# A change to a kernel

A Trainium2 kernel in Tile. Each change is traced through the code before it is run; then its result is given, and at the end why.

## The inputs

From the reference program:

~~~python
D_MODEL = 1024
BATCH = 1
SEQ = 2048
DEPTH = 2
N_MIXERS = 2
EPS = 1e-6
GLA_HEADS = 4
GLA_DK = D_MODEL // 2
GLA_DV = D_MODEL
GLA_HEAD_DK = GLA_DK // GLA_HEADS
GLA_HEAD_DV = GLA_DV // GLA_HEADS
GLA_GATE_RANK = 16
GLA_GATE_TAU = 16.0
GLA_CHUNK = 64
GLA_IN = 2 * GLA_DK + 2 * GLA_DV + GLA_GATE_RANK
CONV_E = D_MODEL
CONV_K = 31
CONV_IN = 3 * CONV_E
N_GLA_LAYERS = (DEPTH + 1) // 2
N_CONV_LAYERS = DEPTH // 2
kernel_name = 'hybrid_gla_conformer_gated'
_drawn_inputs = setup_inputs
def setup_inputs(seed: int = 0) -> dict:
    key = jax.random.key(seed)
    ks = jax.random.split(key, 16)
    f32 = jnp.float32
    nrm = lambda k, shape, s: jax.random.normal(k, shape, f32) * s
    return {
        'x': nrm(ks[0], (BATCH, SEQ, D_MODEL), 1.0),
        'norm_w': 1.0 + nrm(ks[1], (DEPTH, D_MODEL), 0.02),
        'final_norm_w': 1.0 + nrm(ks[2], (D_MODEL,), 0.02),
        'gla_w_in': nrm(ks[3], (N_GLA_LAYERS, D_MODEL, GLA_IN), D_MODEL ** -0.5),
        'gla_w_g2': nrm(ks[4], (N_GLA_LAYERS, GLA_GATE_RANK, GLA_DK), GLA_GATE_RANK ** -0.5),
        'gla_b_g': nrm(ks[5], (N_GLA_LAYERS, GLA_DK), 0.02),
        'gla_gn_w': 1.0 + nrm(ks[6], (N_GLA_LAYERS, GLA_DV), 0.02),
        'gla_w_out': nrm(ks[7], (N_GLA_LAYERS, GLA_DV, D_MODEL), GLA_DV ** -0.5),
        'conv_w_in': nrm(ks[8], (N_CONV_LAYERS, D_MODEL, CONV_IN), D_MODEL ** -0.5),
        'conv_dw_w': nrm(ks[9], (N_CONV_LAYERS, CONV_K, CONV_E), CONV_K ** -0.5),
        'conv_dw_b': nrm(ks[10], (N_CONV_LAYERS, CONV_E), 0.02),
        'conv_ln_w': 1.0 + nrm(ks[11], (N_CONV_LAYERS, CONV_E), 0.02),
        'conv_ln_b': nrm(ks[12], (N_CONV_LAYERS, CONV_E), 0.02),
        'conv_w_out': nrm(ks[13], (N_CONV_LAYERS, CONV_E, D_MODEL), CONV_E ** -0.5),
    }
def setup_inputs(seed=0):
    import zlib
    import numpy as np
    out = dict(_drawn_inputs(seed))
    spreads = {}
    factors = {'final_norm_w': 2.785,
     'gla_b_g': 8.0,
     'gla_gn_w': 5.079,
     'conv_dw_b': 5.21,
     'conv_ln_w': 8.0,
     'conv_ln_b': 8.0}
    for name, (base, spread) in spreads.items():
        noise = np.random.default_rng([zlib.crc32(name.encode()), seed]).standard_normal(out[name].shape)
        drawn = base * np.exp(spread * noise) if base else spread * noise
        out[name] = __import__('jax').numpy.asarray(drawn.astype(out[name].dtype))
    for name, factor in factors.items():
        out[name] = (out[name] * factor).astype(out[name].dtype)
    return out
~~~

## The kernel

This version passes the check below.

~~~python
from contextlib import ExitStack
import concourse.bass as bass
import concourse.tile as tile
from concourse import mybir
from concourse._compat import with_exitstack
F32 = mybir.dt.float32
F32R = mybir.dt.float32r
I32 = mybir.dt.int32
AF = mybir.ActivationFunctionType
ALU = mybir.AluOpType
P = 128
D = 1024
T = 2048
TH = 1024
NB = 512
KT = D // P
HEADS = 4
CK = 64
EPS = 1e-6
TAU = 16.0
DK = 128
DV = 256
TAPS = 31
HALO = 15
SIDE = 4
C_NW1, C_NW2, C_FW, C_BG, C_GN, C_DWB, C_LNW, C_LNB, C_DWE, C_DWO = (
    0, 8, 16, 24, 28, 36, 44, 52, 60, 188)
C_COLS = 308
@with_exitstack
def kernel_body(
    ctx: ExitStack,
    tc: tile.TileContext,
    xT: bass.AP,
    wall: bass.AP,
    wg: bass.AP,
    wg2: bass.AP,
    cst: bass.AP,
    ident_d: bass.AP,
    masks_d: bass.AP,
    out: bass.AP,
):
    nc = tc.nc
    act, dve, pool, pe, sp = nc.scalar, nc.vector, nc.gpsimd, nc.tensor, nc.sync
    x1d = tc.dram_tile((D, T), F32, name="x1_scratch")
    gd = tc.dram_tile((2, D, TH), F32, name="g_scratch")
    szd = tc.dram_tile((2, D, TH), F32, name="sz_scratch")
    yd = tc.dram_tile((D, TH), F32, name="y_scratch")
    const = ctx.enter_context(tc.tile_pool(name="const", bufs=1))
    actp = ctx.enter_context(tc.tile_pool(name="actp", bufs=16))
    wp = ctx.enter_context(tc.tile_pool(name="wp", bufs=2))
    small = ctx.enter_context(tc.tile_pool(name="small", bufs=4))
    ps_mm = ctx.enter_context(tc.tile_pool(name="ps_mm", bufs=3, space=bass.MemoryType.PSUM))
    ps_b = ctx.enter_context(tc.tile_pool(name="ps_b", bufs=2, space=bass.MemoryType.PSUM))
    ps_m = ctx.enter_context(tc.tile_pool(name="ps_m", bufs=3, space=bass.MemoryType.PSUM))
    def mm_bank():
        return ps_mm.tile([P, NB], F32, name="mm")
    def b_bank():
        return ps_b.tile([P, NB], F32, name="pb")
    def m_bank():
        return ps_m.tile([P, NB], F32, name="pm")
    def cc(base, j, n=1):
        return C[:, base + j:base + j + n]
    C = const.tile([P, C_COLS], F32, name="C")
    sp.dma_start(out=C, in_=cst)
    ident = const.tile([P, P], F32, name="ident")
    ones = const.tile([P, P], F32, name="ones")
    pool.memset(ones, 1.0)
    mhalf = const.tile([P, 8], F32, name="mhalf")
    pool.memset(mhalf, -0.5)
    rt = const.tile([P, 16], F32, name="rt")
    r2 = const.tile([P, 16], F32, name="r2")
    e2 = const.tile([P, 16], F32, name="e2")
    halo = const.tile([P, KT, 2, HALO], F32, name="halo")
    pool.memset(halo, 0.0)
    bcar = const.tile([P, KT], F32, name="bcar")
    pool.tensor_copy(bcar, cc(C_DWB, 0, 8))
    dwb2 = const.tile([P, KT], F32, name="dwb2")
    dwc = const.tile([P, KT, 16], F32, name="dwc")
    U = [("u", j) for j in range(8)]
    Z = [("z", j) for j in range(4)]
    SCHED = [U[:3] + Z[:1] + U[3:5] + Z[1:2] + U[5:7] + Z[2:3] + U[7:] + Z[3:]] * 2
    order = list(range(0, 16)) * 2
    for sched in SCHED:
        order += [16 + j if s == "u" else 24 + j for s, j in sched]
    order += list(range(28, 32)) * 4
    wstate = {"next": 0, "ready": []}
    def load_unit():
        i = wstate["next"]
        if i >= len(order):
            return
        wstate["next"] = i + 1
        u = order[i]
        wh = wp.tile([P, KT, 256], F32R, name="wh")
        wl = wp.tile([P, KT, 256], F32R, name="wl")
        for s in range(2):
            ks = slice(4 * s, 4 * s + 4)
            raw = wp.tile([P, 4, 256], F32, name="wr")
            sp.dma_start(out=raw, in_=wall[u].rearrange("p (k c) -> p k c", c=256)[:, ks, :])
            act.activation(wh[:, ks, :], raw, AF.Copy)
            pool.tensor_tensor(wl[:, ks, :], raw, wh[:, ks, :].bitcast(F32), ALU.subtract)
        wstate["ready"].append((u, wh, wl))
    def next_unit(expect):
        while len(wstate["ready"]) < 2 and wstate["next"] < len(order):
            load_unit()
        u, wh, wl = wstate["ready"].pop(0)
        assert u == expect, (u, expect)
        return wh, wl
    def mm3(ps, terms):
        n = len(terms)
        i = 0
        for sh, sl, mh, ml in terms:
            for s, m in ((sh, mh), (sh, ml), (sl, mh)):
                pe.matmul(ps, s, m, start=(i == 0), stop=(i == 3 * n - 1))
                i += 1
    def proj_f(ps, w, c0, a):
        wh, wl = w
        mm3(ps, [(wh[:, k, c0:c0 + P], wl[:, k, c0:c0 + P], a[k][0], a[k][1]) for k in range(KT)])
    def proj_t(ps, w, a, j):
        wh, wl = w
        s = slice(j * P, (j + 1) * P)
        mm3(ps, [(a[k][0][:, s], a[k][1][:, s], wh[:, k, :], wl[:, k, :]) for k in range(KT)])
    def act_pair():
        return (actp.tile([P, NB], F32R, name="ah"), actp.tile([P, NB], F32R, name="al"))
    def inv_rms(acc, v4, r4, scale=1.0 / D):
        ps = m_bank()
        for j in range(4):
            pe.matmul(ps[:, j:j + 1], acc[:, j * P:(j + 1) * P], ones[:, 0:1], start=True, stop=True)
        dve.tensor_scalar(v4, ps[:, 0:4], scale, EPS, ALU.mult, ALU.add)
        pool.tensor_tensor(r4, v4, mhalf[:, 0:4], ALU.pow)
    def broadcast(r4, pl, tag):
        dg = pl.tile([P, 4, P], F32, name=tag)
        dve.tensor_tensor(
            dg, ident[:, None, :].to_broadcast([P, 4, P]),
            r4[:, :, None].to_broadcast([P, 4, P]), ALU.mult)
        ps = m_bank()
        pe.matmul(ps, ones, dg.rearrange("p a b -> p (a b)"), start=True, stop=True)
        return ps
    def accumulate(acc, sq, first):
        if not first:
            pool.tensor_tensor(acc, acc, sq, ALU.add)
    l1 = ExitStack()
    s2 = l1.enter_context(tc.tile_pool(name="s2", bufs=24))
    l1p = l1.enter_context(tc.tile_pool(name="l1p", bufs=1))
    l1c = l1.enter_context(tc.tile_pool(name="l1c", bufs=1))
    def t2():
        return s2.tile([P, NB], F32, name="t2")
    S = [l1c.tile([P, DV], F32, name=f"S{h}") for h in range(HEADS)]
    wgs = l1c.tile([P, KT, P], F32R, name="wgs")
    g2t = l1c.tile([96, HEADS * DK], F32R, name="g2t")
    wgr = l1c.tile([P, KT, 16], F32, name="wgr")
    g2r = l1c.tile([96, HEADS * DK], F32, name="g2r")
    masks = l1c.tile([P, 192], I32, name="masks")
    scanm = l1c.tile([P, NB], F32, name="scanm")
    pool.memset(scanm, 1.0)
    pool.memset(scanm.rearrange("p (a c) -> p a c", c=CK)[:, :, 0:1], 0.0)
    sT = [l1c.tile([P, P], F32, name=f"sT{i}") for i in range(3)]
    for t in sT:
        pool.memset(t, 0.0)
    def load_small():
        sp.dma_start(out=wgr, in_=wg)
        wgv = wgs.rearrange("p k (r s j) -> p k r s j", r=4, s=2)
        for r in range(4):
            act.activation(wgv[:, :, r, 0, :], wgr, AF.Copy)
        for r in range(4):
            dve.tensor_tensor(wgv[:, :, r, 1, :], wgr, wgv[:, :, r, 0, :].bitcast(F32), ALU.subtract)
    def load_small2():
        sp.dma_start(out=ident, in_=ident_d)
        sp.dma_start(out=g2r, in_=wg2)
        sp.dma_start(out=masks, in_=masks_d)
        act.activation(g2t, g2r, AF.Copy)
        dve.tensor_tensor(g2t[64:96], g2r[64:96], g2t[64:96].bitcast(F32), ALU.subtract)
        pool.tensor_tensor(dwb2, cc(C_DWB, 0, 8), cc(C_DWB, 0, 8), ALU.add)
        dwe = cc(C_DWE, 0, 128).rearrange("p (k m) -> p k m", m=16)
        dwo = cc(C_DWO, 0, 120).rearrange("p (k m) -> p k m", m=15)
        pool.tensor_tensor(dwc[:, :, 1:16], dwe[:, :, 1:16], dwo, ALU.add)
        pool.tensor_copy(dwc[:, :, 0:1], dwe[:, :, 0:1])
    def prep_x(hf):
        a, acc = [[], []], []
        for b in range(2):
            t0 = hf * TH + b * NB
            sa = l1p.tile([P, NB], F32, name="acc", bufs=2)
            for k in range(KT):
                hi, lo = act_pair()
                raw = t2()
                sp.dma_start(out=raw, in_=xT[k * P:(k + 1) * P, t0:t0 + NB])
                sq = sa if k == 0 else t2()
                act.activation(hi, raw, AF.Copy, scale=cc(C_NW1, k))
                act.activation(sq, raw, AF.Square)
                accumulate(sa, sq, k == 0)
                dve.scalar_tensor_tensor(lo, raw, cc(C_NW1, k), hi.bitcast(F32), ALU.mult, ALU.subtract)
                a[b].append((hi, lo))
            acc.append(sa)
        return a, acc
    def gate_low(hf, a, acc):
        g3s = []
        for b in range(2):
            q = hf * 8 + b * 4
            v4, r4 = small.tile([P, 4], F32, name="v4"), rt[:, q:q + 4]
            inv_rms(acc[b], v4, r4)
            pool.tensor_tensor(r2[:, q:q + 4], r4, r4, ALU.mult)
            dve.tensor_scalar(e2[:, q:q + 4], v4, EPS * DK, None, ALU.mult)
            rb = broadcast(r4, s2, "t2")
            rbs = t2()
            act.activation(rbs[0:96], rb[0:96], AF.Copy)
            ps = mm_bank()
            n = 0
            for k in range(KT):
                for m in a[b][k]:
                    pe.matmul(ps, wgs[:, k, :], m, start=(n == 0), stop=(n == 15))
                    n += 1
            gv = t2()
            dve.tensor_tensor(gv[0:96], ps[0:96], rbs[0:96], ALU.mult)
            g3 = l1p.tile([96, NB], F32R, name="g3", bufs=2)
            act.activation(g3, gv[0:96], AF.Copy)
            dve.tensor_tensor(g3[32:64], gv[32:64], g3[32:64].bitcast(F32), ALU.subtract)
            g3s.append(g3)
        return g3s
    def gate(h, g3):
        ps = m_bank()
        pe.matmul(ps, g2t[:, h * DK:(h + 1) * DK], g3, start=True, stop=True)
        ab, mn, bb, E = t2(), t2(), t2(), t2()
        act.activation(ab, ps, AF.Abs, bias=cc(C_BG, h))
        dve.tensor_scalar(mn, ps, cc(C_BG, h), 0.0, ALU.add, ALU.min)
        act.activation(ab, ab, AF.Exp, scale=-1.0)
        act.activation(ab, ab, AF.Ln, bias=1.0)
        pool.tensor_tensor(mn, mn, ab, ALU.subtract)
        dve.tensor_tensor_scan(bb, scanm, mn, 0.0, ALU.mult, ALU.add)
        act.activation(E, bb, AF.Exp, scale=1.0 / TAU)
        act.activation(bb, bb, AF.Exp, scale=-1.0 / TAU)
        return E, bb
    def qk(h, w, a_b, EE):
        E, Ei = EE
        Ev = E.rearrange("p (i s c) -> p i s c", s=2, c=CK)
        q_ps = mm_bank()
        proj_f(q_ps, w, 0, a_b)
        Q = l1p.tile([P, 4, 3, CK], F32, name="Q", bufs=3)
        dve.tensor_tensor(Q[:, :, 0:3:2, :], q_ps.rearrange("p (i s c) -> p i s c", s=2, c=CK), Ev, ALU.mult)
        dve.tensor_tensor(
            Q[:, :, 1, :], Q[:, :, 2, :], Ev[:, :, 0, CK - 1:CK].to_broadcast([P, 4, CK]), ALU.mult)
        k_ps = mm_bank()
        proj_f(k_ps, w, P, a_b)
        ki, kd = t2(), t2()
        dve.tensor_tensor(ki, k_ps, Ei, ALU.mult)
        kiv = ki.rearrange("p (i s c) -> p i s c", s=2, c=CK)
        kdv = kd.rearrange("p (i s c) -> p i s c", s=2, c=CK)
        eA = Ev[:, :, 0, CK - 1:CK].to_broadcast([P, 4, CK])
        eB = Ev[:, :, 1, CK - 1:CK].to_broadcast([P, 4, CK])
        pool.tensor_tensor(kdv[:, :, 0, :], kiv[:, :, 0, :], eA, ALU.mult)
        pool.tensor_tensor(kdv[:, :, 0, :], kdv[:, :, 0, :], eB, ALU.mult)
        pool.tensor_tensor(kdv[:, :, 1, :], kiv[:, :, 1, :], eB, ALU.mult)
        dec = l1p.tile([P, 4], F32, name="dec", bufs=4)
        pool.tensor_tensor(dec, Ev[:, :, 0, CK - 1], Ev[:, :, 1, CK - 1], ALU.mult)
        kt_ps = m_bank()
        for j in range(4):
            pe.transpose(kt_ps[:, j * P:(j + 1) * P], kd[:, j * P:(j + 1) * P], ident)
        kT = t2()
        act.activation(kT, kt_ps, AF.Copy)
        return Q, ki, kT, dec
    cnt = [0]
    late = []
    def run_late(n):
        while len(late) > n:
            late.pop(0)()
    def core(hf, h, i, v, sz, qkb, sink):
        Q, ki, kT, dec = qkb
        j = i % 4
        js = slice(j * P, (j + 1) * P)
        first = hf == 0 and i == 0
        st = sT[cnt[0] % 3]
        cnt[0] += 1
        def scores():
            s_ps = m_bank()
            pe.matmul(s_ps[:, 0:192], ki[:, js], Q[:, j].rearrange("p s c -> p (s c)"), start=True, stop=True)
            dve.copy_predicated(st[0:CK, :], masks[0:CK, 0:P], s_ps[0:CK, 0:P])
            dve.copy_predicated(st[CK:P, CK:P], masks[CK:P, P:P + CK], s_ps[CK:P, P:P + CK])
        def mix():
            o_ps = b_bank()[:, 0:DV]
            if not first:
                pe.matmul(o_ps, Q[:, j, 0:2].rearrange("p s c -> p (s c)"), S[h], start=True, stop=False)
            pe.matmul(o_ps, st, v, start=first, stop=True)
            if not (hf == 1 and i == 7):
                kv = b_bank()[:, 0:DV]
                pe.matmul(kv, kT[:, js], v, start=True, stop=True)
                if first:
                    dve.tensor_copy(S[h], kv)
                else:
                    dve.scalar_tensor_tensor(S[h], S[h], dec[:, j:j + 1], kv, ALU.mult, ALU.add)
            g = l1p.tile([P, DV], F32, name="g", bufs=3)
            ss = small.tile([P, 1], F32, name="ss")
            act.activation(g, o_ps, AF.Square, scale=1.0 / 16.0, accum_out=ss)
            pool.tensor_tensor(ss, ss, e2[:, hf * 8 + i:hf * 8 + i + 1], ALU.add)
            pool.tensor_tensor(ss, ss, mhalf[:, 0:1], ALU.pow)
            dve.scalar_tensor_tensor(g, o_ps, ss, sz, ALU.mult, ALU.mult)
            sink["g", i] = g
        def turn():
            g = sink.pop(("g", i))
            if i % 2 == 0:
                sink["t"] = m_bank()
            gt = sink["t"]
            for c in range(2):
                o = c * 256 + (i % 2) * P
                pe.transpose(gt[:, o:o + P], g[:, c * P:(c + 1) * P], ident)
            if i % 2 == 1:
                st = t2()
                for c in range(2):
                    cs = slice(c * 256, (c + 1) * 256)
                    act.activation(st[:, cs], gt[:, cs], AF.Copy, scale=cc(C_GN, 2 * h + c))
                if h < HEADS - 1:
                    for c in range(2):
                        r0 = (2 * h + c) * P
                        sp.dma_start(
                            out=gd[hf, r0:r0 + P, (i - 1) * P:(i + 1) * P],
                            in_=st[:, c * 256:(c + 1) * 256])
                else:
                    sink["stage"].append(st)
        return scores, mix, turn
    def head(hf, h, a, EEs, g3s, stage):
        base = 3 * h
        w = next_unit(base)
        qkb = []
        for b in range(2):
            run_late(1 if b == 0 else 0)
            qkb.append(qk(h, w, a[b], EEs[b]))
        run_late(0)
        w = next_unit(base + 1)
        vs = []
        nxt = []
        for i in range(8):
            ps = mm_bank()[:, 0:DV]
            proj_t(ps, w, a[i // 4], i % 4)
            v = l1p.tile([P, DV], F32, name="v", bufs=10)
            act.activation(v, ps, AF.Copy, scale=r2[:, hf * 8 + i:hf * 8 + i + 1])
            vs.append(v)
            if h < HEADS - 1 and i in (1, 3):
                nxt.append(gate(h + 1, g3s[i // 2]))
        w = next_unit(base + 2)
        sink = {"stage": stage}
        todo = []
        for i in range(8):
            ps = mm_bank()[:, 0:DV]
            proj_t(ps, w, a[i // 4], i % 4)
            sz = l1p.tile([P, DV], F32, name="sz", bufs=4)
            act.activation(sz, ps, AF.Silu, scale=rt[:, hf * 8 + i:hf * 8 + i + 1])
            todo.append(core(hf, h, i, vs[i], sz, qkb[i // 4], sink))
            todo[i][0]()
            if i >= 1:
                todo[i - 1][1]()
            if i >= 2:
                todo[i - 2][2]()
        late.extend([todo[7][1], todo[6][2], todo[7][2]])
        return nxt
    def out1(hf, stage):
        a = [[], []]
        for b in range(2):
            for k in range(KT):
                hi, lo = act_pair()
                if k < 6:
                    raw = t2()
                    sp.dma_start(out=raw, in_=gd[hf, k * P:(k + 1) * P, b * NB:(b + 1) * NB])
                    act.activation(hi, raw, AF.Copy)
                    dve.tensor_tensor(lo, raw, hi.bitcast(F32), ALU.subtract)
                else:
                    for s in range(2):
                        src = stage[b * 2 + s][:, (k - 6) * 256:(k - 5) * 256]
                        ds = slice(s * 256, (s + 1) * 256)
                        act.activation(hi[:, ds], src, AF.Copy)
                        dve.tensor_tensor(lo[:, ds], src, hi[:, ds].bitcast(F32), ALU.subtract)
                a[b].append((hi, lo))
        accs = [l1p.tile([P, NB], F32, name="acc", bufs=2) for _ in range(2)]
        for u in range(4):
            w = next_unit(12 + u)
            for b in range(2):
                t0 = hf * TH + b * NB
                for c in range(2):
                    ch = 2 * u + c
                    xr = t2()
                    sp.dma_start(out=xr, in_=xT[ch * P:(ch + 1) * P, t0:t0 + NB])
                    ps = mm_bank()
                    proj_f(ps, w, c * P, a[b])
                    dve.tensor_tensor(xr, ps, xr, ALU.add)
                    sp.dma_start(out=x1d[ch * P:(ch + 1) * P, t0:t0 + NB], in_=xr)
                    sq = accs[b] if ch == 0 else t2()
                    act.activation(sq, xr, AF.Square)
                    accumulate(accs[b], sq, ch == 0)
        for b in range(2):
            v4 = small.tile([P, 4], F32, name="v4")
            q = hf * 8 + b * 4
            inv_rms(accs[b], v4, rt[:, q:q + 4])
    load_small()
    for hf in range(2):
        if hf == 0:
            load_unit()
        a, acc = prep_x(hf)
        if hf == 0:
            load_small2()
        g3s = gate_low(hf, a, acc)
        stage = []
        EEs = [gate(0, g3s[b]) for b in range(2)]
        for h in range(HEADS):
            EEs = head(hf, h, a, EEs, g3s, stage)
        run_late(0)
        out1(hf, stage)
    l1.close()
    l2 = ctx
    s2 = l2.enter_context(tc.tile_pool(name="s2b", bufs=11))
    l2p = l2.enter_context(tc.tile_pool(name="l2p", bufs=1))
    def t2():
        return s2.tile([P, NB], F32, name="t2")
    def acc_tile():
        return l2p.tile([P, NB], F32, name="acc", bufs=3)
    def d_tile():
        return l2p.tile([P, NB], F32, name="d", bufs=24)
    bg = []
    credit = [0.0]
    def pump(pe_us, dve_us):
        credit[0] += pe_us - dve_us
        while bg and credit[0] > 0:
            cost, fn = bg.pop(0)
            credit[0] -= cost
            fn()
        if not bg:
            credit[0] = min(credit[0], 0.0)
    def drain(n):
        while len(bg) > n:
            bg.pop(0)[1]()
    def conv(hf, c, u, dst, S1):
        st = {}
        ue, uo = u[:, 0, :], u[:, 1, :]
        def begin():
            s = l2p.tile([P, HALO + NB], F32, name="s", bufs=1)
            pool.tensor_tensor(s, ue, uo, ALU.add)
            st["s"] = s
            pool.tensor_copy(st["B"][:, 0:1], bcar[:, c:c + 1])
        def tap(which, m):
            if which == "A":
                return ue[:, m:m + NB], cc(C_DWE, c * 16 + m)
            if which == "B":
                return uo[:, 1 + m:1 + m + NB], cc(C_DWO, c * 15 + m)
            return st["s"][:, m:m + NB], dwc[:, c, m:m + 1]
        def side(which):
            def fn():
                st[which] = l2p.tile([P, NB + 1], F32, name="conv" + which, bufs=2)
                acc = st["p" + which] = st[which][:, 1:NB + 1]
                for m in range(SIDE):
                    src, w = tap(which, m)
                    p = acc if m == 0 else t2()
                    if m == 0 and which == "B":
                        act.activation(p, src, AF.Identity, scale=w, bias=cc(C_DWB, c))
                    else:
                        act.activation(p, src, AF.Copy, scale=w)
                    if m > 0:
                        pool.tensor_tensor(acc, acc, p, ALU.add)
            return fn
        def chain(which, m0, m1, n):
            def fn():
                first = 0 if which == "C" else SIDE
                if m0 == first:
                    st["ps"] = b_bank()
                ps = st["ps"]
                for m in range(m0, m1):
                    src, w = tap(which, m)
                    dstm = ps
                    if m == n - 1 and which != "C":
                        dstm = st["p" + which]
                    if m > first:
                        dve.scalar_tensor_tensor(dstm, src, w, ps, ALU.mult, ALU.add)
                    elif which == "C":
                        dve.scalar_tensor_tensor(dstm, src, w, st["pA"], ALU.mult, ALU.subtract)
                    else:
                        dve.scalar_tensor_tensor(dstm, src, w, st["p" + which], ALU.mult, ALU.add)
            return fn
        def even():
            d = d_tile()
            pool.tensor_tensor(d, st["pA"], st["B"][:, 0:NB], ALU.add)
            dst[0].append(d)
            pool.tensor_copy(bcar[:, c:c + 1], st["B"][:, NB:NB + 1])
        def odd():
            d = d_tile()
            dve.scalar_tensor_tensor(
                d, st["ps"], dwb2[:, c:c + 1], st["B"][:, 1:NB + 1], ALU.add, ALU.subtract)
            dst[1].append(d)
        def sums():
            for p in range(2):
                if c == 0:
                    continue
                if c == 1:
                    t = acc_tile()
                    pool.tensor_tensor(t, dst[p][0], dst[p][1], ALU.add)
                    S1.append(t)
                else:
                    pool.tensor_tensor(S1[p], S1[p], dst[p][c], ALU.add)
        items = []
        for which, n in (("A", 16), ("B", 15), ("C", 16)):
            m0 = 0 if which == "C" else SIDE
            while m0 < n:
                m1 = min(n, m0 + 4)
                items.append((0.6 * (m1 - m0), chain(which, m0, m1, n)))
                m0 = m1
            if which == "B":
                items.append((0.0, even))
        items.append((0.7, odd))
        items.append((0.0, sums))
        for fn in (side("A"), side("B"), begin):
            fn()
        return items
    def layernorm(hf, dst, S1, y_out):
        st = {"rb": [None, None]}
        def mean(p):
            def fn():
                ps = m_bank()
                pe.matmul(ps, ones, S1[p], start=True, stop=True)
                mu = t2()
                act.activation(mu, ps, AF.Copy, scale=-1.0 / D)
                st[("mu", p)] = mu
            return fn
        def centre(p, k):
            def fn():
                d = dst[p][k]
                eng = pool if (k % 2 == 0) else dve
                eng.tensor_tensor(d, d, st[("mu", p)], ALU.add)
                if k == 0:
                    sq = st[("S2", p)] = S1[p]
                else:
                    sq = t2()
                act.activation(sq, d, AF.Square)
                accumulate(st[("S2", p)], sq, k == 0)
            return fn
        def scale(p):
            def fn():
                v4, r4 = small.tile([P, 4], F32, name="v4"), small.tile([P, 4], F32, name="r4")
                inv_rms(st[("S2", p)], v4, r4)
                ps = broadcast(r4, s2, "t2")
                rb = t2()
                act.activation(rb, ps, AF.Copy)
                st[("rb", p)] = rb
            return fn
        def norm(k):
            def fn():
                sil = [t2(), t2()]
                for p in range(2):
                    d = dst[p][k]
                    dve.tensor_tensor(d, d, st[("rb", p)], ALU.mult)
                    for b in range(2):
                        act.activation(
                            sil[b].rearrange("p (t s) -> p t s", s=2)[:, :, p], d[:, b * 256:(b + 1) * 256],
                            AF.Silu, scale=cc(C_LNW, k), bias=cc(C_LNB, k))
                for b in range(2):
                    z = t2()
                    sp.dma_start(out=z, in_=szd[hf, k * P:(k + 1) * P, b * NB:(b + 1) * NB])
                    pool.tensor_tensor(z, z, sil[b], ALU.mult)
                    y_out(k, b, z)
            return fn
        items = []
        for p in range(2):
            items.append((0.0, mean(p)))
        for k in range(KT):
            for p in range(2):
                items.append((0.6 if k % 2 else 0.0, centre(p, k)))
        for p in range(2):
            items.append((0.7, scale(p)))
        for k in range(KT):
            items.append((1.2, norm(k)))
        return items
    def split(src):
        hi, lo = act_pair()
        act.activation(hi, src, AF.Copy)
        dve.tensor_tensor(lo, src, hi.bitcast(F32), ALU.subtract)
        return hi, lo
    def prep_x1(hf):
        a = [[], []]
        for b in range(2):
            t0 = hf * TH + b * NB
            q = hf * 8 + b * 4
            ps = broadcast(rt[:, q:q + 4], s2, "t2")
            rb = t2()
            act.activation(rb, ps, AF.Copy)
            for k in range(KT):
                xr = t2()
                sp.dma_start(out=xr, in_=x1d[k * P:(k + 1) * P, t0:t0 + NB])
                dve.scalar_tensor_tensor(xr, xr, cc(C_NW2, k), rb, ALU.mult, ALU.mult)
                a[b].append(split(xr))
        return a
    def in2(hf, sched, y_out):
        a = prep_x1(hf)
        dst, S1 = [[], []], []
        for kind, j in sched:
            if kind == "u":
                w = next_unit(16 + j)
                u = l2p.tile([P, 2, HALO + NB], F32, name="u", bufs=3)
                pool.tensor_copy(u[:, :, 0:HALO], halo[:, j])
                for b in range(2):
                    g_ps = mm_bank()
                    proj_f(g_ps, w, P, a[b])
                    sg = t2()
                    act.activation(sg, g_ps, AF.Sigmoid)
                    pump(5.2, 0.0)
                    a_ps = mm_bank()
                    proj_f(a_ps, w, 0, a[b])
                    o = HALO + b * 256
                    dve.tensor_tensor(
                        u[:, :, o:o + 256].rearrange("p s t -> p t s"),
                        a_ps.rearrange("p (t s) -> p t s", s=2),
                        sg.rearrange("p (t s) -> p t s", s=2), ALU.mult)
                    pump(5.2, 0.65)
                if hf == 0:
                    pool.tensor_copy(halo[:, j], u[:, :, NB:NB + HALO])
                bg.extend(conv(hf, j, u, dst, S1))
                if j == KT - 1:
                    bg.extend(layernorm(hf, dst, S1, y_out))
            else:
                w = next_unit(24 + j)
                for b in range(2):
                    for c in range(2):
                        ch = 2 * j + c
                        ps = mm_bank()
                        proj_f(ps, w, c * P, a[b])
                        z = t2()
                        act.activation(z, ps, AF.Silu)
                        sp.dma_start(out=szd[hf, ch * P:(ch + 1) * P, b * NB:(b + 1) * NB], in_=z)
                        pump(5.2, 0.0)
    def out2(hf, a):
        for b in range(2):
            t0 = hf * TH + b * NB
            xs = []
            acc = acc_tile()
            for u in range(4):
                w = next_unit(28 + u)
                for c in range(2):
                    ch = 2 * u + c
                    xr = d_tile()
                    sp.dma_start(out=xr, in_=x1d[ch * P:(ch + 1) * P, t0:t0 + NB])
                    ps = mm_bank()
                    proj_f(ps, w, c * P, a[b])
                    dve.tensor_tensor(xr, ps, xr, ALU.add)
                    sq = acc if ch == 0 else t2()
                    act.activation(sq, xr, AF.Square)
                    accumulate(acc, sq, ch == 0)
                    xs.append(xr)
                    pump(5.2, 0.6)
            v4, r4 = small.tile([P, 4], F32, name="v4"), small.tile([P, 4], F32, name="r4")
            inv_rms(acc, v4, r4)
            rb = broadcast(r4, s2, "t2")
            for k in range(KT):
                dve.scalar_tensor_tensor(xs[k], xs[k], cc(C_FW, k), rb, ALU.mult, ALU.mult)
                sp.dma_start(out=out[k * P:(k + 1) * P, t0:t0 + NB], in_=xs[k])
            pump(0.0, 4.8)
    spilled = []
    def y_spill(k, b, z):
        spilled.append((k, b))
        sp.dma_start(out=yd[k * P:(k + 1) * P, b * NB:(b + 1) * NB], in_=z)
    yb = [[], []]
    def y_keep(k, b, z):
        yb[b].append(split(z))
    in2(0, SCHED[0], y_spill)
    in2(1, SCHED[1], y_keep)
    while len(spilled) < 2 * KT:
        bg.pop(0)[1]()
    a = [[], []]
    for b in range(2):
        for k in range(KT):
            raw = t2()
            sp.dma_start(out=raw, in_=yd[k * P:(k + 1) * P, b * NB:(b + 1) * NB])
            a[b].append(split(raw))
    out2(0, a)
    drain(0)
    out2(1, yb)
def _launch(arrays, outs, body):
    import numpy as np
    import concourse.bacc as bacc
    from concourse.bass_utils import run_bass_kernel_spmd
    nc = bacc.Bacc("TRN2", target_bir_lowering=False, num_devices=1)
    args = []
    feed = {}
    for name, a in arrays.items():
        a = np.ascontiguousarray(a)
        feed[f"in_{name}_dram"] = a
        args.append(nc.dram_tensor(f"in_{name}_dram", a.shape, mybir.dt.from_np(a.dtype), kind="ExternalInput").ap())
    for i, shape in enumerate(outs):
        args.append(nc.dram_tensor(f"out_{i}_dram", shape, F32, kind="ExternalOutput").ap())
    with tile.TileContext(nc, schedule_with_timeline_sim=True) as tc:
        body(tc, *args)
    r = run_bass_kernel_spmd(nc, [feed], core_ids=[0])
    return [r.results[0][f"out_{i}_dram"] for i in range(len(outs))]
def kernel(x, norm_w, final_norm_w, gla_w_in, gla_w_g2, gla_b_g, gla_gn_w, gla_w_out,
           conv_w_in, conv_dw_w, conv_dw_b, conv_ln_w, conv_ln_b, conv_w_out):
    import numpy as np
    w1, wo1 = np.asarray(gla_w_in)[0], np.asarray(gla_w_out)[0]
    w2, wo2 = np.asarray(conv_w_in)[0], np.asarray(conv_w_out)[0]
    units = []
    for h in range(HEADS):
        units.append(np.concatenate([w1[:, h * 128:(h + 1) * 128], w1[:, 512 + h * 128:512 + (h + 1) * 128]], 1))
        units.append(w1[:, 1024 + h * 256:1024 + (h + 1) * 256])
        units.append(w1[:, 2048 + h * 256:2048 + (h + 1) * 256])
    units += [wo1[:, j * 256:(j + 1) * 256] for j in range(4)]
    for c in range(8):
        units.append(np.concatenate([w2[:, c * 128:(c + 1) * 128], w2[:, 1024 + c * 128:1024 + (c + 1) * 128]], 1))
    units += [w2[:, 2048 + j * 256:2048 + (j + 1) * 256] for j in range(4)]
    units += [wo2[:, j * 256:(j + 1) * 256] for j in range(4)]
    wall = np.stack([u.reshape(KT, P, 256).transpose(1, 0, 2).reshape(P, KT * 256) for u in units])
    def cols(v):
        return np.asarray(v).reshape(-1, P).T
    dw = np.asarray(conv_dw_w)[0].T.reshape(KT, P, TAPS).transpose(1, 0, 2)
    cst = np.concatenate([
        cols(np.asarray(norm_w)[0]), cols(np.asarray(norm_w)[1]), cols(final_norm_w),
        cols(np.asarray(gla_b_g)[0]), cols(np.asarray(gla_gn_w)[0]), cols(np.asarray(conv_dw_b)[0]),
        cols(np.asarray(conv_ln_w)[0]), cols(np.asarray(conv_ln_b)[0]),
        dw[:, :, 0::2].reshape(P, KT * 16), dw[:, :, 1::2].reshape(P, KT * 15)], 1)
    tri = (np.arange(CK)[:, None] <= np.arange(CK)[None, :]).astype(np.int32)
    masks = np.concatenate([np.tile(tri, (2, 1)), np.ones((P, CK), np.int32), np.tile(tri, (2, 1))], 1)
    arrays = {
        "xT": np.asarray(x)[0].T,
        "wall": wall,
        "wg": w1[:, 3072:].reshape(KT, P, 16).transpose(1, 0, 2),
        "wg2": np.tile(np.asarray(gla_w_g2)[0], (6, 1)),
        "cst": cst,
        "ident": np.eye(P, dtype=np.float32),
        "masks": masks,
    }
    (o,) = _launch(arrays, [(D, T)], kernel_body)
    return np.ascontiguousarray(o.T)[None]
~~~

## The check

Each version is built for the chip and then run in the instruction-level simulator with its race detector on. The run must end, and the outputs must be finite and agree with the reference within bounds. A version can fail by a data race, a semaphore race, a deadlock, NaN or inf, wrong values, a read of memory that it has not written, or a refusal by the build. The simulator fills memory that was never written with NaN and refuses most reads of bytes that still belong to an earlier tile. Tile gives a tile its slot at its first write; tiles of one tag take their slots in the order in which the code first writes them, while other ready work may be reordered; a deadlock over slots is found when the kernel is built.

## Change 1, to the kernel above

~~~diff
--- before.py
+++ after.py
@@ -23,6 +23,7 @@
 TAPS = 31
 HALO = 15
 SIDE = 4
+PRIO = 300
 C_NW1, C_NW2, C_FW, C_BG, C_GN, C_DWB, C_LNW, C_LNB, C_DWE, C_DWO = (
     0, 8, 16, 24, 28, 36, 44, 52, 60, 188)
 C_COLS = 308
@@ -100,8 +101,9 @@
             pool.tensor_tensor(wl[:, ks, :], raw, wh[:, ks, :].bitcast(F32), ALU.subtract)
         wstate["ready"].append((u, wh, wl))
     def next_unit(expect):
-        while len(wstate["ready"]) < 2 and wstate["next"] < len(order):
-            load_unit()
+        with tc.high_priority(offset=PRIO):
+            while len(wstate["ready"]) < 2 and wstate["next"] < len(order):
+                load_unit()
         u, wh, wl = wstate["ready"].pop(0)
         assert u == expect, (u, expect)
         return wh, wl
@@ -128,18 +130,37 @@
         dve.tensor_scalar(v4, ps[:, 0:4], scale, EPS, ALU.mult, ALU.add)
         pool.tensor_tensor(r4, v4, mhalf[:, 0:4], ALU.pow)
     def broadcast(r4, pl, tag):
-        dg = pl.tile([P, 4, P], F32, name=tag)
+        dg = pl.tile([P, NB], F32, name=tag, **({"bufs": 4} if tag == "b2" else {}))
         dve.tensor_tensor(
-            dg, ident[:, None, :].to_broadcast([P, 4, P]),
+            dg.rearrange("p (a b) -> p a b", b=P), ident[:, None, :].to_broadcast([P, 4, P]),
             r4[:, :, None].to_broadcast([P, 4, P]), ALU.mult)
         ps = m_bank()
-        pe.matmul(ps, ones, dg.rearrange("p a b -> p (a b)"), start=True, stop=True)
+        pe.matmul(ps, ones, dg, start=True, stop=True)
         return ps
+    def factor(q, pl, tag, dst):
+        ps = broadcast(rt[:, q:q + 4], pl, tag)
+        act.activation(dst, ps, AF.Copy)
+        return dst
+    def split(src):
+        hi, lo = act_pair()
+        act.activation(hi, src, AF.Copy)
+        dve.tensor_tensor(lo, src, hi.bitcast(F32), ALU.subtract)
+        return hi, lo
+    def prep_x1(hf, rbs, temp):
+        a = [[], []]
+        for b in range(2):
+            t0 = hf * TH + b * NB
+            for k in range(KT):
+                xr = temp()
+                sp.dma_start(out=xr, in_=x1d[k * P:(k + 1) * P, t0:t0 + NB])
+                dve.scalar_tensor_tensor(xr, xr, cc(C_NW2, k), rbs[b], ALU.mult, ALU.mult)
+                a[b].append(split(xr))
+        return a
     def accumulate(acc, sq, first):
         if not first:
             pool.tensor_tensor(acc, acc, sq, ALU.add)
     l1 = ExitStack()
-    s2 = l1.enter_context(tc.tile_pool(name="s2", bufs=24))
+    s2 = l1.enter_context(tc.tile_pool(name="s2", bufs=22))
     l1p = l1.enter_context(tc.tile_pool(name="l1p", bufs=1))
     l1c = l1.enter_context(tc.tile_pool(name="l1c", bufs=1))
     def t2():
@@ -400,29 +421,35 @@
             EEs = head(hf, h, a, EEs, g3s, stage)
         run_late(0)
         out1(hf, stage)
+    a = prep_x1(0, [factor(4 * b, s2, "t2", t2()) for b in range(2)], t2)
     l1.close()
     l2 = ctx
-    s2 = l2.enter_context(tc.tile_pool(name="s2b", bufs=11))
-    l2p = l2.enter_context(tc.tile_pool(name="l2p", bufs=1))
+    s2 = l2.enter_context(tc.tile_pool(name="s2b", bufs=4, reuse_waits="tile"))
+    l2p = l2.enter_context(tc.tile_pool(name="l2p", bufs=1, reuse_waits="tile"))
     def t2():
         return s2.tile([P, NB], F32, name="t2")
+    def b2():
+        return l2p.tile([P, NB], F32, name="b2", bufs=4)
     def acc_tile():
-        return l2p.tile([P, NB], F32, name="acc", bufs=3)
+        return l2p.tile([P, NB], F32, name="acc", bufs=4)
     def d_tile():
         return l2p.tile([P, NB], F32, name="d", bufs=24)
-    bg = []
+    bg, bg2 = [], []
     credit = [0.0]
+    def bg_step():
+        cost = 0.0
+        for q in (bg, bg2):
+            if q:
+                c, fn = q.pop(0)
+                cost += c
+                fn()
+        return cost
     def pump(pe_us, dve_us):
         credit[0] += pe_us - dve_us
-        while bg and credit[0] > 0:
-            cost, fn = bg.pop(0)
-            credit[0] -= cost
-            fn()
+        while bg or bg2:
+            credit[0] -= bg_step()
         if not bg:
             credit[0] = min(credit[0], 0.0)
-    def drain(n):
-        while len(bg) > n:
-            bg.pop(0)[1]()
     def conv(hf, c, u, dst, S1):
         st = {}
         ue, uo = u[:, 0, :], u[:, 1, :]
@@ -443,7 +470,7 @@
                 acc = st["p" + which] = st[which][:, 1:NB + 1]
                 for m in range(SIDE):
                     src, w = tap(which, m)
-                    p = acc if m == 0 else t2()
+                    p = acc if m == 0 else l2p.tile([P, NB], F32, name="prod", bufs=2)
                     if m == 0 and which == "B":
                         act.activation(p, src, AF.Identity, scale=w, bias=cc(C_DWB, c))
                     else:
@@ -509,34 +536,36 @@
             def fn():
                 ps = m_bank()
                 pe.matmul(ps, ones, S1[p], start=True, stop=True)
-                mu = t2()
+                mu = b2()
                 act.activation(mu, ps, AF.Copy, scale=-1.0 / D)
                 st[("mu", p)] = mu
             return fn
         def centre(p, k):
             def fn():
                 d = dst[p][k]
-                eng = pool if (k % 2 == 0) else dve
+                eng = pool if (k % 2 == 0 and hf == 0) else dve
                 eng.tensor_tensor(d, d, st[("mu", p)], ALU.add)
                 if k == 0:
                     sq = st[("S2", p)] = S1[p]
                 else:
-                    sq = t2()
+                    sq = b2()
                 act.activation(sq, d, AF.Square)
-                accumulate(st[("S2", p)], sq, k == 0)
+                if k > 0:
+                    add = dve if (k % 2 == 0 or (hf == 1 and k > 4)) else pool
+                    add.tensor_tensor(st[("S2", p)], st[("S2", p)], sq, ALU.add)
             return fn
         def scale(p):
             def fn():
                 v4, r4 = small.tile([P, 4], F32, name="v4"), small.tile([P, 4], F32, name="r4")
                 inv_rms(st[("S2", p)], v4, r4)
-                ps = broadcast(r4, s2, "t2")
-                rb = t2()
+                ps = broadcast(r4, l2p, "b2")
+                rb = b2()
                 act.activation(rb, ps, AF.Copy)
                 st[("rb", p)] = rb
             return fn
         def norm(k):
             def fn():
-                sil = [t2(), t2()]
+                sil = [b2(), b2()]
                 for p in range(2):
                     d = dst[p][k]
                     dve.tensor_tensor(d, d, st[("rb", p)], ALU.mult)
@@ -545,9 +574,9 @@
                             sil[b].rearrange("p (t s) -> p t s", s=2)[:, :, p], d[:, b * 256:(b + 1) * 256],
                             AF.Silu, scale=cc(C_LNW, k), bias=cc(C_LNB, k))
                 for b in range(2):
-                    z = t2()
+                    z = b2()
                     sp.dma_start(out=z, in_=szd[hf, k * P:(k + 1) * P, b * NB:(b + 1) * NB])
-                    pool.tensor_tensor(z, z, sil[b], ALU.mult)
+                    (pool if hf == 0 or b == 1 else dve).tensor_tensor(z, z, sil[b], ALU.mult)
                     y_out(k, b, z)
             return fn
         items = []
@@ -561,61 +590,46 @@
         for k in range(KT):
             items.append((1.2, norm(k)))
         return items
-    def split(src):
-        hi, lo = act_pair()
-        act.activation(hi, src, AF.Copy)
-        dve.tensor_tensor(lo, src, hi.bitcast(F32), ALU.subtract)
-        return hi, lo
-    def prep_x1(hf):
-        a = [[], []]
-        for b in range(2):
-            t0 = hf * TH + b * NB
-            q = hf * 8 + b * 4
-            ps = broadcast(rt[:, q:q + 4], s2, "t2")
-            rb = t2()
-            act.activation(rb, ps, AF.Copy)
-            for k in range(KT):
-                xr = t2()
-                sp.dma_start(out=xr, in_=x1d[k * P:(k + 1) * P, t0:t0 + NB])
-                dve.scalar_tensor_tensor(xr, xr, cc(C_NW2, k), rb, ALU.mult, ALU.mult)
-                a[b].append(split(xr))
-        return a
-    def in2(hf, sched, y_out):
-        a = prep_x1(hf)
+    def in2(hf, sched, a, y_out):
         dst, S1 = [[], []], []
-        for kind, j in sched:
+        for n, (kind, j) in enumerate(sched):
+            if hf == 0 and n == len(sched) - 2:
+                for b in range(2):
+                    rbs.append(factor(8 + 4 * b, l2p, "b2", acc_tile()))
             if kind == "u":
                 w = next_unit(16 + j)
                 u = l2p.tile([P, 2, HALO + NB], F32, name="u", bufs=3)
                 pool.tensor_copy(u[:, :, 0:HALO], halo[:, j])
                 for b in range(2):
-                    g_ps = mm_bank()
-                    proj_f(g_ps, w, P, a[b])
-                    sg = t2()
-                    act.activation(sg, g_ps, AF.Sigmoid)
-                    pump(5.2, 0.0)
-                    a_ps = mm_bank()
-                    proj_f(a_ps, w, 0, a[b])
-                    o = HALO + b * 256
-                    dve.tensor_tensor(
-                        u[:, :, o:o + 256].rearrange("p s t -> p t s"),
-                        a_ps.rearrange("p (t s) -> p t s", s=2),
-                        sg.rearrange("p (t s) -> p t s", s=2), ALU.mult)
-                    pump(5.2, 0.65)
+                    with tc.high_priority(offset=PRIO):
+                        g_ps = mm_bank()
+                        proj_f(g_ps, w, P, a[b])
+                        sg = t2()
+                        act.activation(sg, g_ps, AF.Sigmoid)
+                        a_ps = mm_bank()
+                        proj_f(a_ps, w, 0, a[b])
+                        o = HALO + b * 256
+                        dve.tensor_tensor(
+                            u[:, :, o:o + 256].rearrange("p s t -> p t s"),
+                            a_ps.rearrange("p (t s) -> p t s", s=2),
+                            sg.rearrange("p (t s) -> p t s", s=2), ALU.mult)
+                    pump(10.4, 0.65)
                 if hf == 0:
                     pool.tensor_copy(halo[:, j], u[:, :, NB:NB + HALO])
                 bg.extend(conv(hf, j, u, dst, S1))
                 if j == KT - 1:
-                    bg.extend(layernorm(hf, dst, S1, y_out))
+                    q = bg2 if hf == 0 else bg
+                    bg.append((0.0, lambda: q.extend(layernorm(hf, dst, S1, y_out))))
             else:
                 w = next_unit(24 + j)
                 for b in range(2):
                     for c in range(2):
                         ch = 2 * j + c
-                        ps = mm_bank()
-                        proj_f(ps, w, c * P, a[b])
-                        z = t2()
-                        act.activation(z, ps, AF.Silu)
+                        with tc.high_priority(offset=PRIO):
+                            ps = mm_bank()
+                            proj_f(ps, w, c * P, a[b])
+                            z = t2()
+                            act.activation(z, ps, AF.Silu)
                         sp.dma_start(out=szd[hf, ch * P:(ch + 1) * P, b * NB:(b + 1) * NB], in_=z)
                         pump(5.2, 0.0)
     def out2(hf, a):
@@ -627,11 +641,12 @@
                 w = next_unit(28 + u)
                 for c in range(2):
                     ch = 2 * u + c
-                    xr = d_tile()
-                    sp.dma_start(out=xr, in_=x1d[ch * P:(ch + 1) * P, t0:t0 + NB])
-                    ps = mm_bank()
-                    proj_f(ps, w, c * P, a[b])
-                    dve.tensor_tensor(xr, ps, xr, ALU.add)
+                    with tc.high_priority(offset=PRIO):
+                        xr = d_tile()
+                        sp.dma_start(out=xr, in_=x1d[ch * P:(ch + 1) * P, t0:t0 + NB])
+                        ps = mm_bank()
+                        proj_f(ps, w, c * P, a[b])
+                        dve.tensor_tensor(xr, ps, xr, ALU.add)
                     sq = acc if ch == 0 else t2()
                     act.activation(sq, xr, AF.Square)
                     accumulate(acc, sq, ch == 0)
@@ -649,12 +664,15 @@
         spilled.append((k, b))
         sp.dma_start(out=yd[k * P:(k + 1) * P, b * NB:(b + 1) * NB], in_=z)
     yb = [[], []]
+    rbs = []
     def y_keep(k, b, z):
         yb[b].append(split(z))
-    in2(0, SCHED[0], y_spill)
-    in2(1, SCHED[1], y_keep)
+    in2(0, SCHED[0], a, y_spill)
+    with tc.high_priority(offset=PRIO):
+        a = prep_x1(1, rbs, t2)
+    in2(1, SCHED[1], a, y_keep)
     while len(spilled) < 2 * KT:
-        bg.pop(0)[1]()
+        bg_step()
     a = [[], []]
     for b in range(2):
         for k in range(KT):
@@ -662,7 +680,8 @@
             sp.dma_start(out=raw, in_=yd[k * P:(k + 1) * P, b * NB:(b + 1) * NB])
             a[b].append(split(raw))
     out2(0, a)
-    drain(0)
+    while bg:
+        bg_step()
     out2(1, yb)
 def _launch(arrays, outs, body):
     import numpy as np
~~~

### Trace

1. Hunks in order.
- `PRIO`; `next_unit` loads weights (tags `wh`, `wl`, `wr`) at high priority.
- `broadcast` takes a flat `[P, NB]` tile under a tag, with `bufs` 4 for `b2`. `factor` is new; `split` and `prep_x1` move up.
- `s2` goes from 24 to 22 slots; `prep_x1(0, ...)` now runs before `l1.close()`.
- `s2b` goes from 11 to 4 slots. Tag `b2` has 4, `acc` goes from 3 to 4, `prod` has 2. Both pools take `reuse_waits="tile"`.
- `bg` is joined by `bg2` and `bg_step`; `pump` loses its credit test and `drain` is gone.
- The layernorm takes `b2` tiles and moves some work between pool and dve.
- `in2` takes `a`; `rbs` lives in `acc` tiles; pumps are merged; layernorm items are queued by a lambda.
- `out2` gets high priority. The main sequence calls `prep_x1(1, ...)` and then loops on `bg_step`.

2. Space. The second-layer pools removed 7 slots of `s2b` (14 KiB). They added one `acc` (2 KiB), four `b2` (8 KiB) and two `prod` (4 KiB), 14 KiB in all. The two changes cancel, and the first layer shrinks by 4 KiB. No growth.

3. Is `broadcast` still legal with its flat tile? `dg.rearrange("p (a b) -> p a b", b=P)` gives 128 x 4 x 128, and the matmul streams 512 columns into one bank. These are the same bytes as before. In `factor`, ScalarE reads PSUM and writes SBUF, which is legal.

4. Who writes `rt` before the early `prep_x1(0)`? `out1(0)` ends with `inv_rms(accs[b], v4, rt[:, q:q + 4])` for q = 0 and 4, and `out1(1)` does so for 8 and 12. `factor(4*b, ...)` reads 0 and 4 afterwards. `x1d` half 0 is likewise written in `out1(0)`. Each tile is written under the name that is read, and Tile tracks the dependency. The two factor tiles use 2 of 22 slots. This closes.

5. The `acc` tag: in `in2(0)`, `S1` holds two. At n = 10 of 12 entries (the `u` 7 entry) `rbs` gains two, giving four. In `in2(1)` two more are asked for. By then the first pair is last read by layernorm 0 and `rbs` by `prep_x1(1)`, both earlier in the code. This closes.

6. Does moving elementwise work between engines break anything? The `centre` and `norm` operands are all SBUF F32. The GpSimd ops there touch no PSUM, so the Trainium skill's rule that GpSimd cannot access PSUM is kept. The dve ops take two SBUF inputs starting at partition 0. This closes.

7. When do the queued items run? `pump` now holds:
`while bg or bg2:` / `credit[0] -= bg_step()`.
Credit no longer stops it, so every call empties both lists. First trip: `u` 0 has its pumps with empty lists, then `conv(0)` is appended; the pump in `u` 1 drains it. Last trip: after `u` 7, `conv(7)` and the lambda are appended. The first pump of `z` 3 runs conv 7, then the lambda, then the whole layernorm. For hf = 0 this goes through `bg2`, with `spilled` reaching 16. For hf = 1 it goes through `bg`, and `y_keep` runs 16 times. The lambda's `q` is the local of its own `in2` call, so it reaches the right list.

8. How many `b2` tiles are live in a layernorm? `mean` makes mu0 and mu1, both read up to `centre(p, 7)`. With one or two `sq` tiles that makes at most four, and each `sq` is released by its add. `scale(0)` makes dg and rb0, `scale(1)` makes dg and rb1. Each dg is released by its matmul, and the mu tiles are dead. rb0 and rb1 remain.

9. First trip of `norm`, k = 0: `sil = [b2(), b2()]`. The Silu writes of both sil tiles need rb0 and rb1, since `dve.tensor_tensor(d, d, st[("rb", p)], ALU.mult)` feeds them. The slots now hold rb0, rb1, sil0 and sil1: four of four. Next comes `z = b2()`, first written by `sp.dma_start(out=z, in_=szd[...])`. It needs a fifth slot.

10. Can one of the four be released first? sil0 is last read by `tensor_tensor(z, z, sil[b], ALU.mult)`, which needs this z. sil1 waits on the second z, which is first written later. rb0 and rb1 are read again by `norm(1)` to `norm(7)`. The scaling of `d` in those steps could be taken early, but the slots are released only once `norm(7)` has read them. Is that reachable without z? `norm(1)`'s dve multiply writes `d` in place and takes no `b2` tile, and likewise those up to k = 7. All rb readers could therefore be scheduled ahead, releasing rb0 and rb1 while z waits. Step 9 alone is a cycle only if the builder does not look that far, so it is not certain.

11. Next, the `actp` tags `ah` and `al`, 16 slots each. `in2(1)` holds 16 pairs in `a`. By step 7, `y_keep` asks for 16 pairs in the first pump of `z` 3, while three of its projections are still to be written in the code. Those take banks, `t2` and loaded weights, not `ah`, so they can go ahead and release `a`. Then `yb` takes all 16 slots. Its last readers are the matmuls of `out2(1, yb)`.

12. After `in2(1)`, `while len(spilled) < 2 * KT` makes no trip. Then `a[b].append(split(raw))` asks for pair 17 of this stretch. First writes of a tag follow code order, so this `ah` comes after all 16 of `yb` and needs one of them released. A release needs all its readers in `out2(1)`, for every one of the four units.

13. Could `out2(1)`'s matmuls go before `out2(0)`'s? Their weights are positions 9 to 16 of the closing run of units 28 to 31. Tag `wh` has 2 slots. `out2(0)` takes positions 1 to 8, and position 3 needs position 1 released by `out2(0)`'s matmuls, which read the `a` that has no slot. The circle is: `a` split, `yb` release, `out2(1)` matmul, weight slot, `out2(0)` matmul, `a` split. No reordering opens it, since both tags keep their write order.

14. Did the old code meet the same count? Credit held items back, and the old sequence drained the rest after `out2(0, a)`, so `yb` pairs could be written behind `a`. The new `while bg: bg_step()` at that place finds an empty list.

15. Forecast: the circle of step 13 is certain on every schedule; the `b2` shortage of step 9 points the same way, possibly sooner. No data value is involved, and the build's slot allocation should find that instructions wait on each other for ever.

Verdict before the run: it deadlocks (chance of passing: 3 in 100).

### Result

The version deadlocked.

~~~text
DeadlockException: Deadlock detected!
Tile wr_13286 (needed by I-13287, InstDMACopy from kernel.py::99) is waiting for a slot of tag 'wr' (without tag= or offset=, a tile's tag is its name) of pool 'wp' (bufs=2); all of that tag's slots are held by wr_13214, wr_13218.
Tile wh_13212 (needed by I-13216, InstActivation from kernel.py::100) is waiting for a slot of tag 'wh' (without tag= or offset=, a tile's tag is its name) of pool 'wp' (bufs=2); all of that tag's slots are held by wh_12600, wh_13142.
Tile d_14100 (needed by I-14101, InstDMACopy from kernel.py::646) is waiting for a slot of tag 'd' (without tag= or offset=, a tile's tag is its name) of pool 'l2p' (bufs=24); all of that tag's slots are held by d_13152, d_13181, d_13222, d_13253, d_13294, d_13325, d_13366, d_13397, d_13468, d_13497, d_13538, d_13569, d_13610, d_13641, d_13682, d_13713, d_13784, d_13813, d_13854, d_13885, d_13926, d_13957, d_13998, d_14029.
Tile ah_13047 (needed by I-13049, InstActivation from kernel.py::146) is waiting for a slot of tag 'ah' (without tag= or offset=, a tile's tag is its name) of pool 'actp' (bufs=16); all of that tag's slots are held by ah_12796, ah_12803, ah_12818, ah_12825, ah_12840, ah_12847, ah_12862, ah_12869, ah_12884, ah_12891, ah_12906, ah_12913, ah_12928, ah_12935, ah_12950, ah_12957.
Tile t2_13069 (needed by I-13070, InstDMACopy from kernel.py::680) is waiting for a slot of tag 't2' (without tag= or offset=, a tile's tag is its name) of pool 's2b' (bufs=4); all of that tag's slots are held by t2_13045, t2_13051, t2_13057, t2_13063.
If the tiles on a line above must be live at the same time, raise bufs= for their tag or give some of them another tag.
  line 738, in kernel: (o,) = _launch(arrays, [(D, T)], kernel_body)
  line 699, in _launch: with tile.TileContext(nc, schedule_with_timeline_sim=True) as tc:
~~~

## Trying a fix

Steps 12 and 13 found it: ah_13047 waits while ah_12796 to ah_12957 fill the 16 slots, and wh_13212 is stuck behind wh_12600 and wh_13142. Step 7 names the line, `while bg or bg2:`. The repair restores its credit test, since more slots would leave layernorm early.

~~~diff
--- before.py
+++ after.py
@@ -447,5 +447,5 @@
     def pump(pe_us, dve_us):
         credit[0] += pe_us - dve_us
-        while bg or bg2:
+        while (bg or bg2) and credit[0] > 0:
             credit[0] -= bg_step()
         if not bg:
~~~

Credit is at most 0 before `z` 3, whose pumps add 20.8. Seven full chain items plus the 1.8 and 2.4 ones cost 21.0, so conv 7 keeps its last chain and the lambda stays queued. No `yb` pair then precedes `split(raw)`, and `norm` reads `szd` only after every write. `out2(0)` adds 36.8 against about 18.9 left. The risks are the four `b2` slots and `reuse_waits`; live `d` tiles reach 24 of 24. Chance of passing: 88 in 100.

The patched version passed the check.

The run confirms the build, the race check and the values in the simulator, not the credit sums; the patched version was not run on a chip. The patch cures the fault and gives up only the emptying of both lists at each `pump`. In the forecast, "`out2(0)` adds 36.8" holds for its first half before `pump(0.0, 4.8)`; the second adds as much. The order still rests on the pump estimates; `layernorm` could be queued after the splits instead.

## Why change 1 failed

The stated rule that tiles of one tag are first written in code order decides the case, because the splits of `a` and the `yb` pairs share the `ah` tag. In the kernel before the change, the test `credit[0] > 0` in `pump` held the layernorm items of the second half back until those splits had been traced.

The same loop brings a second fault, which the deadlock hid. The first pump of `z` 3 comes after only one of its four stores to `szd`. `norm(6)` and `norm(7)` then load parts of `szd` that the code writes later. Tile takes dependencies in code order, so such a load waits for no store and reads memory that has not been written. This is so in both halves. With the test restored, `z` 3 ends with conv 7 unfinished, so every store precedes these loads.

On a chip. The build stops while the instructions are being ordered, so no program exists and nothing reaches a chip.

The trace in hindsight. Steps 7 and 11 to 13 decided it and hold.

The doubt of steps 9 and 10 is settled. The `b2` shortage did not stop the build: the `yb` tiles made at the end of each `norm` hold slots, no `b2` line is printed, and the patched version passes with four `b2` slots.

Step 15's "possibly sooner" did not happen. Its "No data value is involved" overlooks the early `szd` loads, although step 7 had already placed the whole layernorm in the first pump of `z` 3. Step 14 is right that credit held the items back, so that the `yb` pairs came behind `a`, and the pass of the patched version supports this. It is wrong that the old code drained the rest after `out2(0, a)`: by the same costs about 18.9 was left after `in2(1)`, and the pumps in the first half of `out2(0, a)`, which add 36.8, ran all of it, so `drain(0)` had nothing to do.

To carry over. When a change to a deferred-work queue alters where its items are traced, count the slots their outputs take and check that no earlier consumer needs a later tile of the same tag before those outputs can be released. Check also that everything the items read is written earlier in the code.
